# A change to a kernel

A Trainium2 kernel in Tile. Each change is traced through the code before it is run; then its result is given, and at the end why.

## The inputs

From the reference program:

~~~python
D_MODEL = 2048
BATCH = 1
SEQ = 256
DEPTH = 1
N_HEADS = 16
HEAD_DIM = 128
D_LIN = N_HEADS * HEAD_DIM
CONV_QKV = 4
CHUNK = 64
POOL_WINDOWS = (2, 4, 8, 16)
N_POOL_GROUPS = len(POOL_WINDOWS)
D_POOL = D_MODEL
POOL_GROUP_DIM = D_POOL // N_POOL_GROUPS
D_FF = 5632
CONV_FFN = 3
EPS = 1e-6
D_IN_PROJ = 4 * D_LIN + 2 * N_HEADS + D_POOL + 2 * D_MODEL
kernel_name = "hybrid_gdn_pool_convglu_trunk"
_drawn_inputs = setup_inputs
def setup_inputs(seed: int = 0) -> dict:
    key = jax.random.key(seed)
    ks = jax.random.split(key, 20)
    f32 = jnp.float32
    def nrm(k, shape, scale):
        return jax.random.normal(k, shape, f32) * scale
    def gain(k, shape):
        return 1.0 + 0.02 * jax.random.normal(k, shape, f32)
    x = jax.random.normal(ks[0], (BATCH, SEQ, D_MODEL), f32)
    a_init = jax.random.uniform(ks[4], (DEPTH, N_HEADS), f32, 1.0, 16.0)
    dt = jnp.exp(jax.random.uniform(ks[5], (DEPTH, N_HEADS), f32, np.log(1e-3), np.log(1e-1)))
    dt_bias = dt + jnp.log(-jnp.expm1(-dt))
    return {
        "x": x,
        "norm_mix_w": gain(ks[1], (DEPTH, D_MODEL)),
        "w_in": nrm(ks[2], (DEPTH, D_MODEL, D_IN_PROJ), D_MODEL ** -0.5),
        "conv_qkv_w": nrm(ks[3], (DEPTH, CONV_QKV, 3 * D_LIN), CONV_QKV ** -0.5),
        "a_log": jnp.log(a_init),
        "dt_bias": dt_bias,
        "gdn_norm_w": gain(ks[6], (DEPTH, HEAD_DIM)),
        "pool_w": nrm(ks[7], (DEPTH, N_POOL_GROUPS, POOL_GROUP_DIM, POOL_GROUP_DIM), POOL_GROUP_DIM ** -0.5),
        "pool_scale": gain(ks[8], (DEPTH, D_POOL)),
        "w_out": nrm(ks[9], (DEPTH, D_MODEL, D_MODEL), D_MODEL ** -0.5),
        "norm_ffn_w": gain(ks[10], (DEPTH, D_MODEL)),
        "w_up": nrm(ks[11], (DEPTH, D_MODEL, 2 * D_FF), D_MODEL ** -0.5),
        "conv_ffn_w": nrm(ks[12], (DEPTH, CONV_FFN, D_FF), CONV_FFN ** -0.5),
        "conv_ffn_b": nrm(ks[13], (DEPTH, D_FF), 0.02),
        "w_down": nrm(ks[14], (DEPTH, D_FF, D_MODEL), D_FF ** -0.5),
        "norm_final_w": gain(ks[15], (D_MODEL,)),
    }
def setup_inputs(seed=0):
    import zlib
    import numpy as np
    out = dict(_drawn_inputs(seed))
    spreads = {}
    factors = {'norm_mix_w': 3.73,
     'gdn_norm_w': 26.761,
     'pool_scale': 22.147,
     'norm_ffn_w': 15.191,
     'conv_ffn_b': 21.378,
     'norm_final_w': 7.545}
    for name, (base, spread) in spreads.items():
        noise = np.random.default_rng([zlib.crc32(name.encode()), seed]).standard_normal(out[name].shape)
        drawn = base * np.exp(spread * noise) if base else spread * noise
        out[name] = __import__('jax').numpy.asarray(drawn.astype(out[name].dtype))
    for name, factor in factors.items():
        out[name] = (out[name] * factor).astype(out[name].dtype)
    return out
~~~

## The kernel

This version passes the check below. Parts that the changes do not touch are left out, as marked.

~~~python
from contextlib import ExitStack
import concourse.bass as bass
import concourse.tile as tile
from concourse import bass_utils, mybir
from concourse._compat import with_exitstack
F32 = mybir.dt.float32
F32R = mybir.dt.float32r
I32 = mybir.dt.int32
AF = mybir.ActivationFunctionType
ALU = mybir.AluOpType
P = 128
S = 256
D = 2048
NH = 16
KD = D // P
DFF = 5632
KF = DFF // P
EPS = 1e-6
WINDOWS = (2, 4, 8, 16)
PAD = 16
NB = 128 + PAD + 128
C_Q, C_K, C_V, C_Z = 0, 2048, 4096, 6144
C_B, C_P, C_GA, C_GB = 8192, 8224, 10272, 12320
B0 = 32
NR = P // B0
AHEAD = 3
class Plan:
    SETS = {AF.Silu: "s", AF.Tanh: "st", AF.Exp: "e", AF.Gelu: "g"}
    def __init__(self):
        self.t = dict(PE=0.0, V=0.0, A=0.0, G=0.0, S=0.0)
        self.ready = self.base = 0.0
        self.queue = 2.5
        self.table = "s"
    def at(self, time):
        self.ready = self.base = time
    def run(self, eng, took):
        self.t[eng] = max(self.t[eng], self.ready) + took
        self.at(self.t[eng])
    def dma(self, eng, out):
        n = 4
        for d in out.shape:
            n *= d
        self.t[eng] = max(self.t[eng], self.base) + (0.42 if eng == "S" else 0.1)
        self.queue = max(self.queue, self.t[eng]) + n / (170e3 if out.shape[-1] <= 32 else 380e3)
        self.ready = max(self.ready, self.queue + 2.0)
# ... lines 46 to 74 left out
    def __init__(self, plan, name, eng):
        self.plan, self.name, self.eng = plan, name, eng
    def __getattr__(self, op):
        def call(out, *args, **kw):
            r = getattr(self.eng, op)(out, *args, **kw)
            self.plan.op(self.name, op, out, args, kw)
            return r
        return call
class Engines:
    def __init__(self, plan, nc):
        for name, eng in dict(PE="tensor", V="vector", A="scalar", G="gpsimd", S="sync").items():
            setattr(self, eng, Timed(plan, name, getattr(nc, eng)))
# ... lines 87 to 107 left out
):
# ... lines 109 to 112 left out
    cpool = ctx.enter_context(tc.tile_pool(name="cpool", bufs=1))
    big = ctx.enter_context(tc.tile_pool(name="big", bufs=1))
    wpool = ctx.enter_context(tc.tile_pool(name="wpool", bufs=AHEAD + 1))
    dpool = ctx.enter_context(tc.tile_pool(name="dram", bufs=2, space=bass.MemoryType.DRAM))
    psm = ctx.enter_context(tc.tile_pool(name="psm", bufs=2, space=bass.MemoryType.PSUM))
    psg = ctx.enter_context(tc.tile_pool(name="psg", bufs=2, space=bass.MemoryType.PSUM))
    ctx.enter_context(tc.manual_schedule())
    cnt = [0]
    def nm(s):
        cnt[0] += 1
        return f"{s}_{cnt[0]}"
    def pa(shape=(P, 512)):
        return psg.tile(list(shape), F32, tag="a", name=nm("psa"))
    def pb(shape=(P, 512)):
        return psg.tile(list(shape), F32, tag="b", name=nm("psb"))
    banks = []
    def bank():
        while len(banks) > 1 and not (banks[-2] and banks[-2] <= now["PE"]):
            yield
        banks.append(None)
        return len(banks) - 1
    def both():
        yield "PE"
        pair = []
        for _ in range(2):
            n = yield from bank()
            pair.append((n, pb([P, 2, S])))
        return pair
    def leave(n):
        banks[n] = plan.ready
    held = {}
    def taken_by(tags):
        return any(held.get(tag, 0.0) > now["PE"] + 0.5 for tag in tags)
    def take(*tags):
        while taken_by(tags):
            yield
        held.update((tag, 1e9) for tag in tags)
    def take_now(*tags):
        ready = plan.ready
        until(lambda: not any(held.get(tag, 0.0) == 1e9 for tag in tags))
        plan.at(max([ready] + [held.get(tag, 0.0) for tag in tags]))
        held.update((tag, 1e9) for tag in tags)
    def give(*tags):
        held.update((tag, plan.ready) for tag in tags)
    def pm():
        return psm.tile([P, 2, 512], F32, tag="m", name=nm("psm"))
    BACKLOG = dict(PE=1e9, V=1.6, A=2.0, G=6.0, S=3.0)
    threads = []
    def follow(th, step):
        if isinstance(step, tuple):
            step, th[0] = step
        th[3] = step or th[3]
        threads.sort(key=lambda th: th[:2])
    def spawn(gen, rank=1):
        cnt[0] += 1
        threads.append([rank, cnt[0], gen, None, plan.ready])
        follow(threads[-1], next(gen))
    def side():
# ... lines 171 to 198 left out
        return count
    def until(done):
        while not done():
            if not side():
                now["PE"] += 0.25
    def cols(w, base, nk):
        return [w[c * 256 : (c + 1) * 256, base : base + 512].rearrange("(k p) f -> p k f", p=P)
                for c in range(nk // 2)]
    srcs = []
    for g in range(5):
        for base in (C_K, C_Q, C_V) if g < 4 else ():
            srcs += cols(w_in[0], base + 512 * g, KD)
            if g == 0 and base == C_K:
                srcs += [w_in[0, c * 1024 : (c + 1) * 1024, C_B : C_B + P].rearrange("(k p) f -> p k f", p=P)
                         for c in range(2)]
        if g:
            for base in (C_Z, C_GA, C_P, C_GB):
                srcs += cols(w_in[0], base + 512 * (g - 1), KD)
            srcs += cols(pool_w[0, g - 1], 0, 4)
    outw = [cols(w_out[0], 512 * c, KD) for c in range(4)]
    srcs += outw[0][:6] + outw[1][:6] + outw[0][6:] + outw[1][6:] + outw[2] + outw[3]
    for c in range(DFF // 512):
        srcs += cols(w_up[0], 512 * c, KD) + cols(w_up[0], DFF + 512 * c, KD)
    down = [cols(w_down[0], 512 * c, KF) for c in range(4)]
    srcs += [down[c][kp] for kp in range(KF // 2) for c in range(4)]
# ... lines 224 to 230 left out
    def soon(eng, time):
        return time <= max(now["PE"], now[eng])
    KEPT = 2
    last = []
    def keep(i):
        j = i - (len(srcs) - 4 * KEPT)
        return last[0][:, j] if 0 <= j < 4 * KEPT - 4 else None
    def fetch():
        i = len(raws)
        src = srcs[i]
        raw = wpool.tile(list(src.shape), F32, tag="raw", name=nm("raw"), bufs=4)
        plan.at(free[i - 4] if i >= 4 else 0.0)
        nc.sync.dma_start(raw, src)
        landed.append(plan.ready)
        raws.append(raw)
    def cast():
        i = len(rounded)
        hi = keep(i)
        hi = wpool.tile(list(raws[i].shape), F32R, tag="whi", name=nm("whi")) if hi is None else hi[:, 0]
        plan.at(max(landed[i], now["PE"] if i > AHEAD else 0.0))
        nc.scalar.copy(hi, raws[i])
        cast_at.append(plan.ready)
        rounded.append(hi)
    def split():
        i = len(made)
        raw, hi = raws[i], rounded[i]
        plan.at(max(cast_at[i], now["PE"] if i > AHEAD else 0.0))
        if hi.shape[1] == 8:
            lo = None
            nc.vector.tensor_tensor(hi[:, :, 32:64], raw[:, :, 0:32], hi[:, :, 0:32].bitcast(F32), op=ALU.subtract)
        else:
            lo = keep(i)
            lo = wpool.tile(list(raw.shape), F32R, tag="wlo", name=nm("wlo")) if lo is None else lo[:, 1]
            nc.vector.tensor_tensor(lo, raw, hi.bitcast(F32), op=ALU.subtract)
        free.append(plan.ready)
        made.append((hi, lo))
    def pipeline():
        i = len(made)
        if i < len(rounded) and soon("V", cast_at[i]):
            return split
        i = len(rounded)
        if i < min(len(raws), taken[0] + AHEAD) and soon("A", landed[i]):
            return cast
        i = len(raws)
        if i < min(len(srcs), len(free) + 4) and soon("S", free[i - 4] if i >= 4 else 0.0):
            return fetch
        return None
    def weights():
        n = taken[0]
        taken[0] += 1
        side()
        for done, step in ((raws, fetch), (rounded, cast), (made, split)):
            while len(done) <= n:
                step()
        plan.at(free[n])
        return made[n]
    def gemm_a(lh, ll, nk, steps=None, ps=None, before=None):
        ps = pm() if ps is None else ps
        for c in range(nk // 2) if steps is None else steps:
            if before is not None:
                before(c)
            plan.at(0.0)
            hi, lo = weights()
            for kk in range(2):
                k = 2 * c + kk
                if kk:
                    side()
                for t in range(2):
                    mm(ps[:, t, :], lh(k, t), hi[:, kk, :], start=(k == 0), stop=False)
                    mm(ps[:, t, :], ll(k, t), hi[:, kk, :], start=False, stop=False)
                    mm(ps[:, t, :], lh(k, t), lo[:, kk, :], start=False, stop=(k == nk - 1))
        return ps
    def flip(pool, src, of, rank):
        yield "V", -2
        yield from take("tn")
        b = pool.tile([P, 2, 512], F32, tag="tn", name=nm("tn"))
        nc.vector.transpose(b.rearrange("p t f -> p (t f)"), src.rearrange("p t f -> p (t f)"))
        give(of)
        yield "S"
        d = dpool.tile([512, S], F32, tag="flip", bufs=4, name=nm("flip"))
        dv = d.rearrange("(f i) (t a j) -> a i t f j", i=32, t=2, j=32)
        for a in range(4):
            nc.sync.dma_start(dv[a], b[32 * a : 32 * a + 32].rearrange("p t (f j) -> p t f j", j=32))
        give("tn")
        yield "S", rank
        return d
    def flipped(dst, d):
        nc.sync.dma_start(dst, d.rearrange("(f p) s -> p f s", p=P))
    def flip_back(pool, src, dst, of):
        yield "V"
        yield from take("tn")
        b = pool.tile([P, 4, S], F32, tag="tn", name=nm("tb"))
        nc.vector.transpose(b.rearrange("p h s -> p (h s)"), src.rearrange("p h s -> p (h s)"))
        give(of)
        yield "S"
        d = dpool.tile([S, 512], F32, tag="back", name=nm("back"))
        dv = d.rearrange("(n i) (h a j) -> a i h n j", i=32, h=4, j=32)
        for a in range(4):
            nc.sync.dma_start(dv[a], b[32 * a : 32 * a + 32].rearrange("p h (n j) -> p h n j", j=32))
        give("tn")
        yield "S"
        nc.sync.dma_start(dst.rearrange("p t h d -> p t (h d)"), d.rearrange("(t p) c -> p t c", p=P))
    ones = cpool.tile([P, P], F32, name="ones")
    nc.gpsimd.memset(ones, 1.0)
    ident = cpool.tile([P, P], F32, name="ident")
    nc.gpsimd.affine_select(ident, ones, pattern=[[-1, P]], compare_op=ALU.is_equal, fill=0.0, base=0,
                            channel_multiplier=1)
    epsx = cpool.tile([P, 2], F32, name="epsx")
    nc.gpsimd.memset(epsx, -0.5)
    def mtile(i, shape, dt, name):
        return big.tile(shape, dt, tag=f"m{i}", name=name)
    mix = tc.tile_pool(name="mix", bufs=1)
    mp = mix.__enter__()
    nmrows = mp.tile([KD, P], F32, tag="w1", name="nmrows")
# ... lines 345 to 353 left out
    def run_up(n):
        warm = pa()
        for _ in range(n):
            tc.nc.tensor.matmul(warm[:, 0:P], ones, ones, start=True, stop=True)
    tc.nc.scalar.copy(epsx[:, 0:1], epsx[:, 0:1])
    run_up(6)
    plan.at(nmready)
    nmw = cpool.tile([P, KD], F32, name="nmw")
    pv = pb()
    nc.tensor.transpose(pv[:, :KD], nmrows, ident[:KD, :KD])
    nc.vector.tensor_copy(nmw, pv[:, :KD])
    run_up(3)
    xhl = big.tile([P, KD, 2, S], F32R, tag="xhl", name="xhl")
    xhi, xlo = xhl[:, :, 0, :], xhl[:, :, 1, :]
    turned = []
    def x_turned(k2):
        yield "PE"
        while len(turned) < k2 - 3:
            yield
        n = yield from bank()
        pt = (pa if k2 % 2 else pb)([P, 2, S])
        for kk in range(2):
            k = 2 * k2 + kk
            for t in range(2):
                nc.tensor.transpose(pt[:, kk, t * P : (t + 1) * P], x0[k // 4][0][:, t, (k % 4) * P : (k % 4 + 1) * P],
                                    ident)
        yield "A"
        for kk in range(2):
            k = 2 * k2 + kk
            nc.scalar.activation(xhi[:, k, :], pt[:, kk, :], AF.Copy, scale=nmw[:, k : k + 1])
        yield "V"
        for kk in range(2):
            k = 2 * k2 + kk
            nc.vector.scalar_tensor_tensor(xlo[:, k, :], pt[:, kk, :], nmw[:, k : k + 1], xhi[:, k, :].bitcast(F32),
                                           op0=ALU.mult, op1=ALU.subtract)
        leave(n)
        turned.append(plan.ready)
    def xh(k, t):
        return xhi[:, k, t * P : (t + 1) * P]
    def xl(k, t):
        return xlo[:, k, t * P : (t + 1) * P]
    NV = 16 + KF
    V_FFN, V_CB = 0, 16
    vec = cpool.tile([P, NV], F32, name="vec")
    cqw = cpool.tile([P, 192], F32, name="cqw")
    cfw = cpool.tile([P, 132], F32, name="cfw")
    alb = cpool.tile([P, NH], F32, name="alb")
    dtb = cpool.tile([P, NH], F32, name="dtb")
    gwb = mp.tile([P, P], F32, name="gwb")
    rs1 = cpool.tile([P, 2], F32, name="rs1")
    rsh = cpool.tile([P, 2], F32, name="rsh")
    mats = mp.tile([P, 5, P], F32, tag="TT", name="mats")
    low, tri, ntri, ntail, top = (mats[:, i, :] for i in range(5))
    idb = mp.tile([P, 8, B0], F32, name="idb")
    bands = mp.tile([P, 4, NB], F32, name="bands")
    id2 = mp.tile([64, 32], F32, name="id2")
    half = mp.tile([P, 2, 1], F32, name="half")
    beta = mp.tile([P, 2, NH], F32, name="beta")
    shift = mp.tile([P, 6, NH], F32, name="shift")
    rund = dpool.tile([NH, S], F32, tag="rund", bufs=1, name="rund")
    def rstd(ssq, rs):
        ms = cpool.tile([P, 2], F32, name=nm("ms"))
        nc.vector.tensor_scalar(ms, ssq, 1.0 / D, EPS, op0=ALU.mult, op1=ALU.add)
        nc.gpsimd.tensor_tensor(rs, ms, epsx, op=ALU.pow)
    normed = []
    def norms():
        ssq4 = cpool.tile([P, 2, 4], F32, tag="ssq4", name="ssq4a")
        for c in range(4):
            for t in range(2):
                yield "A"
                plan.at(max(plan.ready, x0[c][1]))
                junk = cpool.tile([P, 512], F32, tag="sqj", name=nm("junk"))
                nc.scalar.activation(junk, x0[c][0][:, t, :], AF.Square, accum_out=ssq4[:, t, c : c + 1])
        yield "V"
        ssq = cpool.tile([P, 2], F32, name="ssq")
# ... lines 429 to 431 left out
        yield "V"
        nc.vector.tensor_scalar(rsh, rs1, 0.5, None, op0=ALU.mult)
    def vectors():
        yield "A"
        yield from take("w2")
        vrows = mp.tile([NV, P], F32, tag="w2", name="vrows")
        cqrows = mp.tile([96, 2, P], F32, tag="U", bufs=2, name="cqrows")
        cfrows = mp.tile([66, 2, P], F32, tag="U", bufs=2, name="cfrows")
# ... lines 440 to 443 left out
        yield "A"
        for off, n, src in ((V_FFN, 16, norm_ffn_w), (V_CB, KF, conv_ffn_b)):
            nc.scalar.dma_start(vrows[off : off + n, :], src[0].rearrange("(r p) -> r p", p=P))
        nc.scalar.dma_start(cfrows, conv_ffn_w.rearrange("o j (r p) -> (o j r) p", p=P)
                            .rearrange("(a q) p -> q a p", a=2))
# ... lines 449 to 452 left out
        for a in range(2):
            nc.tensor.transpose(pv[:, a * 96 : (a + 1) * 96], cqrows[:, a, :], ident[:96, :96])
        yield "V"
        nc.vector.tensor_copy(cqw, pv[:, :192])
        leave(n)
        yield "PE"
        n = yield from bank()
        pv = pb()
        nc.tensor.transpose(pv[:, :NV], vrows, ident[:NV, :NV])
        yield "V"
        nc.vector.tensor_copy(vec, pv[:, :NV])
        leave(n)
        yield "PE"
        n = yield from bank()
        pv = pb()
        for a in range(2):
            nc.tensor.transpose(pv[:, a * 66 : (a + 1) * 66], cfrows[:, a, :], ident[:66, :66])
        yield "V"
        nc.vector.tensor_copy(cfw, pv[:, :132])
        leave(n)
        give("w2")
    def matrices():
        yield "G"
# ... lines 476 to 480 left out
        nc.gpsimd.memset(tri[0:64, 64:P], 0.0)
        nc.gpsimd.tensor_scalar(ntri, tri, -1.0, None, op0=ALU.mult)
        nc.gpsimd.tensor_copy(ntail, ntri)
        nc.gpsimd.tensor_copy(ntail[0:64, 0:64], low[0:64, 0:64])
        nc.gpsimd.memset(top, 0.0)
        nc.gpsimd.memset(top[0:64], 1.0)
        nc.vector.tensor_tensor(id2, ident[:64, 0:32], ident[:64, 32:64], op=ALU.add)
        yield "G"
        for cq in range(4):
            pr = slice(32 * cq, 32 * cq + 32)
            nc.gpsimd.affine_select(idb[pr], ones[pr, 0:1].unsqueeze(2).to_broadcast([32, 8, B0]),
                                    pattern=[[-1, 8], [1, B0]], compare_op=ALU.is_equal, fill=0.0, base=-8 * cq,
                                    channel_multiplier=0)
        tio = mp.tile([P, PAD], F32, name="tio")
        nc.gpsimd.iota(tio, pattern=[[1, PAD]], base=1, channel_multiplier=0, allow_small_or_imprecise_dtypes=True)
        yield "V"
        icnt = mp.tile([P, 4, PAD], F32, name="icnt")
# ... lines 498 to 515 left out
    def strengths(pba):
        yield "V"
        yield from take("w2")
        bat = mp.tile([64, 2, S], F32, tag="w2", name="bat")
# ... lines 520 to 527 left out
        bas = mp.tile([P, 2, 32], F32, name="bas")
# ... lines 529 to 531 left out
        av = mp.tile([P, 2, NH], F32, name="av")
        nc.vector.tensor_tensor(av, bas[:, :, NH : 2 * NH], dtb.unsqueeze(1).to_broadcast([P, 2, NH]), op=ALU.add)
        na = mp.tile([P, 2, NH], F32, name="na")
# ... lines 535 to 538 left out
        uu = mp.tile([P, 2, NH], F32, name="uu")
        nc.scalar.activation(uu, na, AF.Exp)
        ea = mp.tile([P, NH], F32, name="ea")
# ... lines 542 to 544 left out
        s1 = mp.tile([P, 2, NH], F32, name="s1")
# ... lines 546 to 549 left out
        s2 = mp.tile([P, 2, NH], F32, name="s2")
        nc.vector.tensor_tensor(s2, s1, s1, op=ALU.mult)
        lp = mp.tile([P, 2, NH], F32, name="lp")
# ... lines 553 to 562 left out
        glog = mp.tile([P, 2, NH], F32, name="glog")
# ... lines 564 to 577 left out
        runs = mp.tile([NH, S], F32, tag="cd", name="runs")
# ... lines 579 to 584 left out
    def evict(ps):
        until(lambda: normed)
        plan.at(now["PE"])
        take_now("ev")
        e = mp.tile([P, 2, 512], F32, tag="ev", bufs=1, name=nm("ev"))
        for t in range(2):
            nc.scalar.activation(e[:, t, :], ps[:, t, :], AF.Copy, scale=rs1[:, t : t + 1])
        return e
    def conv_silu(d, kind, g, dst):
# ... lines 594 to 596 left out
        y = mp.tile([P, 4, S], F32, tag="cy", bufs=1, name=nm("cy"))
        def w(f, j):
            r = j * 48 + kind * 16 + 4 * g + f
            return cqw[:, r : r + 1]
# ... lines 601 to 619 left out
        for d, src in ((dec1, dec0[:, :, P:S]), (dec0[:, :, 0:P], dec0[:, :, 0:P])):
# ... lines 621 to 631 left out
    def gdn(g, kq, vts, dec0, dec1, res):
        ga0 = mp.tile([P, 4, 512], F32, tag="ga0", name=nm("ga0"))
        ga1 = mp.tile([P, 4, 256], F32, tag="ga1", name=nm("ga1"))
        ssk = mp.tile([P, 2, 4], F32, tag="ssk", name=nm("ssk"))
        nk = mp.tile([P, 2, 4], F32, tag="nk", name=nm("nk"))
        sj = mp.tile([P, 2, 4], F32, tag="sj", name=nm("sj"))
        for h in range(4):
# ... lines 639 to 644 left out
            jk = mp.tile([P, P], F32, tag="jk", name=nm("jk"))
# ... lines 646 to 662 left out
        pnt = mp.tile([P, 2, 4], F32, tag="pnt", name=nm("pnt"))
        spawn(query_squares(kq, pnt), g)
        def lt(h, t):
            return ga0[:, h, 0:P] if t == 0 else ga1[:, h, 0:P]
        cd = mp.tile([P, 2, 2, 2, B0], F32, tag="cd", name=nm("cd"))
# ... lines 668 to 674 left out
        cdd = dpool.tile([8, P, B0], F32, tag="cdd", name=nm("cdd"))
        nc.sync.dma_start(cdd.rearrange("q p i -> p q i"), cd.rearrange("p a t i c -> p (a t i) c"))
        yield "S"
        lb = mp.tile([P, B0, B0], F32, tag="T", name=nm("lb"))
# ... lines 679 to 681 left out
        so = mp.tile([P, 2, 4], F32, tag="so", name=nm("so"))
        tb = mp.tile([P, 8, B0], F32, tag="tb", name=nm("tb"))
        tmp = mp.tile([P, 8, B0], F32, tag="tmp", name=nm("tmp"))
# ... lines 685 to 692 left out
        tbd = dpool.tile([32, 4, 8 * B0], F32, tag="tbd", name=nm("tbd"))
# ... lines 694 to 696 left out
        tct = mp.tile([P, 8, B0], F32, tag="tct", name=nm("tct"))
        nc.sync.dma_start(tct, tbd.rearrange("(q r) a (c i) -> q (r a c) i", q=8, i=B0).rearrange("q p i -> p q i"))
        yield "G"
        Ta = mp.tile([P, 8, P], F32, tag="T", name=nm("T"))
        TTa = mp.tile([P, 8, P], F32, tag="TT", name=nm("TT"))
# ... lines 702 to 707 left out
        tcm = mp.tile([P, 8, B0], F32, tag="tcm", name=nm("tcm"))
        nc.vector.transpose(tcm.rearrange("p q c -> p (q c)"), tct.rearrange("p q c -> p (q c)"))
        for tc_, dst in ((tcm, Ta), (tct, TTa)):
            yield "A"
            for r in range(NR):
                rs = slice(B0 * r, B0 * (r + 1))
                nc.scalar.copy(dst[rs, :, rs], tc_[rs])
        probs = [(t, i) for t in range(2) for i in range(2)]
        T = [Ta[:, 4 * hp : 4 * hp + 4].rearrange("p (t i) c -> p t i c", t=2) for hp in range(2)]
        TT = [TTa[:, 4 * hp : 4 * hp + 4].rearrange("p (t i) c -> p t i c", t=2) for hp in range(2)]
        pairs = [(slice(o, o + 32), slice(o + 32, o + 64)) for o in (0, 64)]
        U = []
        yield "PE"
# ... lines 721 to 727 left out
        for pu in pus:
            yield "A"
            u = mp.tile([P, 2, 2, 32], F32, tag="U", bufs=2, name=nm("U"))
            for lo, up in pairs:
                nc.scalar.copy(u[up], pu[up])
            U.append(u)
        plan.at(max(plan.ready, vts[1]))
        for t in range(2):
            yield "A"
            for h in range(4):
                nc.scalar.activation(vt[:, t, h, :], vt[:, t, h, :], AF.Copy, scale=nk[:, t, h : h + 1])
        yield "PE"
        px = []
# ... lines 741 to 746 left out
        for hp in range(2):
            yield "V"
            for lo, up in pairs:
                nc.vector.tensor_scalar(T[hp][up, :, :, lo], px[hp][up], -1.0, None, op0=ALU.mult)
                nc.vector.transpose(TT[hp][lo, :, :, up], T[hp][up, :, :, lo])
        lo, up = slice(0, 64), slice(64, 128)
        U = []
        yield "PE"
# ... lines 755 to 760 left out
        for pu in pus:
            yield "A"
            u = mp.tile([P, 2, 2, 64], F32, tag="U", bufs=2, name=nm("U"))
            nc.scalar.copy(u[up], pu[up])
            U.append(u)
        yield "PE"
# ... lines 767 to 773 left out
        for hp in range(2):
            nc.vector.tensor_scalar(TT[hp][lo, :, :, up], px[hp][lo], -1.0, None, op0=ALU.mult)
        yield "PE"
        w1 = mp.tile([P, 4, P], F32, tag="w1", name=nm("w1"))
        w2 = mp.tile([P, 4, P], F32, tag="w2", name=nm("w2"))
# ... lines 779 to 781 left out
        yield "A"
        nc.scalar.copy(w1, pw)
        yield "PE"
        pr = pa([P, 4, P])
        for h in range(4):
            mm(pr[:, h, :], ga0[:, h, P : 2 * P], w1[:, h, :], start=True, stop=True)
        yield "V"
        nc.vector.tensor_tensor(vt[:, 1], vt[:, 1], pr, op=ALU.subtract)
        yield "PE"
        pw = pa([P, 4, P])
        for h in range(4):
            mm(pw[:, h, :], TT[h // 2][:, 1, h % 2, :], vt[:, 1, h, :], start=True, stop=True)
        give("vt")
        yield "A"
        nc.scalar.copy(w2, pw)
        yield "PE"
        po = [pa([P, 4, P]) for t in range(2)]
# ... lines 799 to 805 left out
        for t in range(2):
            o = mp.tile([P, 4, P], F32, tag=("w1", "jk3")[t], name=nm("o2"))
            nc.scalar.activation(o, po[t], AF.Square, scale=2 * float(P) ** -0.5)
            o2.append(o)
        yield "V"
        ro = mp.tile([P, 2, 4], F32, tag="ro", name=nm("ro"))
# ... lines 812 to 819 left out
        on = mp.tile([P, 2, 4, P], F32, tag="on", name=nm("on"))
        for t in range(2):
            nc.vector.tensor_tensor(on[:, t], po[t], ro[:, t, :].unsqueeze(2).to_broadcast([P, 4, P]), op=ALU.mult)
        give("heads")
        res.append((on, plan.ready))
    def query_squares(kq, out):
# ... lines 826 to 831 left out
        for h in range(4):
            hs = slice(32 * h, 32 * h + 32)
            mm(pn[hs, :], ones[:, 0:32], q2[:, h, :], start=True, stop=True, skip_group_check=True)
        give("k", "q")
        yield "A"
        qn = mp.tile([P, S], F32, tag="jk2", name=nm("qn"))
        nc.scalar.copy(qn, pn)
        leave(n)
        yield "S"
        qnd = dpool.tile([4, S], F32, tag="qnd", name=nm("qnd"))
# ... lines 842 to 847 left out
    def pooled(e, g, phi, plo):
        pair = yield from both()
        for f2, (n, pt) in enumerate(pair):
            for ff in range(2):
                fs = slice((2 * f2 + ff) * P, (2 * f2 + ff + 1) * P)
                mm(pt[:, ff, P:S], e[:, 1, fs], bands[:, g, P + PAD : NB], start=True, stop=False,
                   skip_group_check=True)
                mm(pt[:, ff, 0 : P + PAD], e[:, 0, fs], bands[:, g, 0 : P + PAD], start=False, stop=True,
                   skip_group_check=True)
        for f2, (n, pt) in enumerate(pair):
            fs = slice(2 * f2, 2 * f2 + 2)
            yield "A"
            nc.scalar.copy(phi[:, fs, :], pt)
            yield "V"
            nc.vector.tensor_tensor(plo[:, fs, :], pt, phi[:, fs, :].bitcast(F32), op=ALU.subtract)
            leave(n)
        give("ev")
    def gate(ps, t2):
        for t in range(2):
            nc.scalar.activation(t2[:, t, :], ps[:, t, :], AF.Tanh, scale=rsh[:, t : t + 1])
    def delta_gate(sz, ta, res):
        yield "V"
        nc.vector.scalar_tensor_tensor(sz, ta, 1.0, sz, op0=ALU.add, op1=ALU.mult)
        give("th")
        yield "V"
        sz4 = sz.rearrange("p t (h d) -> p (t h) d", h=4)
        nc.vector.tensor_tensor(sz4, sz4, gwb.unsqueeze(1).to_broadcast([P, 8, P]), op=ALU.mult)
        while not res:
            yield
        on, ready = res[0]
        plan.at(max(plan.ready, ready))
        yield "V"
        nc.vector.tensor_tensor(sz, on.rearrange("p t h d -> p t (h d)"), sz, op=ALU.mult)
        give("on")
        res.append(plan.ready)
    def mixing(g, sz, ps, psb, tb, res, mh, ml):
        yield "V"
        nc.vector.scalar_tensor_tensor(tb, tb, 1.0, ps, op0=ALU.add, op1=ALU.mult)
        yield "V"
        nc.vector.tensor_tensor(tb, tb, psb.unsqueeze(1).to_broadcast([P, 2, 512]), op=ALU.mult)
        give("psb")
        while len(res) < 2:
            yield
        plan.at(max(plan.ready, res[1]))
        yield "V"
        nc.vector.tensor_tensor(sz, sz, tb, op=ALU.add)
        give("th")
        pair = yield from both()
        for f2, (n, pt) in enumerate(pair):
            for ff in range(2):
                f = 2 * f2 + ff
                for t in range(2):
                    nc.tensor.transpose(pt[:, ff, t * P : (t + 1) * P], sz[:, t, f * P : (f + 1) * P], ident)
        give("sz")
        for f2, (n, pt) in enumerate(pair):
            fs = slice(2 * f2, 2 * f2 + 2)
            yield "A"
            nc.scalar.copy(mh[:, fs, :], pt)
            yield "V"
            nc.vector.tensor_tensor(ml[:, fs, :], pt, mh[:, fs, :].bitcast(F32), op=ALU.subtract)
            leave(n)
    def gates(g):
        ps = gemm_a(xh, xl, KD)
        plan.at(now["PE"])
        take_now("sz")
        sz = mp.tile([P, 2, 512], F32, tag="sz", name=nm("sz"))
        for t in range(2):
            nc.scalar.activation(sz[:, t, :], ps[:, t, :], AF.Silu, scale=rs1[:, t : t + 1])
        ps = gemm_a(xh, xl, KD)
        plan.at(now["PE"])
        take_now("th")
        ta = mp.tile([P, 2, 512], F32, tag="th", name=nm("gate"))
        gate(ps, ta)
        spawn(delta_gate(sz, ta, turns[g]), g)
        e = evict(gemm_a(xh, xl, KD))
        phi = mtile(g, [P, 4, S], F32R, nm("phi"))
        plo = mtile(4 + g, [P, 4, S], F32R, nm("plo"))
        spawn(pooled(e, g, phi, plo), g)
        take_now("psb")
        psb = mp.tile([P, 512], F32, tag="psb", name=nm("psb"))
        nc.scalar.dma_start(psb, pool_scale[0, 512 * g : 512 * g + 512].partition_broadcast(P))
        ps = gemm_a(xh, xl, KD)
        plan.at(now["PE"])
        take_now("th")
        tb = mp.tile([P, 2, 512], F32, tag="th", name=nm("gate"))
        nc.gpsimd.tensor_scalar(psb, psb, 0.5, None, op0=ALU.mult)
        plan.at(now["PE"])
        gate(ps, tb)
        ps = gemm_a(lambda k, t: phi[:, k, t * P : (t + 1) * P], lambda k, t: plo[:, k, t * P : (t + 1) * P], 4)
        mh = mtile(g, [P, 4, S], F32R, f"mhi{g}")
        ml = mtile(4 + g, [P, 4, S], F32R, f"mlo{g}")
        mhi.append(mh)
        mlo.append(ml)
        plan.at(now["PE"])
        spawn(mixing(g, sz, ps, psb, tb, turns[g], mh, ml), g)
    turns = []
    for g in range(4):
# ... lines 945 to 948 left out
        def keys(e, g=g, done=done):
            d = yield from flip(mp, e, "ev", g)
            yield from take("k", "q")
            kq = mp.tile([P, 4, 2, S], F32, tag="kq", bufs=1, name=nm("kq"))
            done.append(kq)
            yield from conv_silu(d, 1, g, kq[:, :, 0, :])
            done.append(plan.ready)
        def queries(e, g=g, done=done):
            d = yield from flip(mp, e, "ev", g)
            while not done:
                yield
            yield from conv_silu(d, 0, g, done[0][:, :, 1, :])
            done.append(plan.ready)
        def heads(g=g, vts=vts, res=res, done=done):
            yield "S"
            yield from take("dec0", "dec1")
            dec0 = mp.tile([P, 4, S], F32, tag="dec0", name=nm("dec0"))
            dec1 = mp.tile([P, 4, P], F32, tag="dec1", name=nm("dec1"))
            yield from decays(g, dec0, dec1)
            while len(done) < 3:
                yield
            plan.at(max(plan.ready, *done[1:]))
            yield "PE"
            yield from take("heads")
            yield from gdn(g, done[0], vts, dec0, dec1, res)
        def values(e, g=g, vts=vts):
            d = yield from flip(mp, e, "ev", g)
            yield from take("vT")
            vT = mp.tile([P, 4, S], F32, tag="vT", bufs=1, name=nm("vT"))
            yield from conv_silu(d, 2, g, vT)
            yield "V"
            yield from take("vt")
            vt = mp.tile([P, 2, 4, P], F32, tag="vt", name=nm("vt"))
            yield from flip_back(mp, vT, vt, "vT")
            vts.append(vt)
            vts.append(plan.ready)
        if g == 0:
            for k2 in range(8):
                plan.at(x0[k2 // 2][1])
                spawn(x_turned(k2), -3)
            def x_next(c):
                until(lambda: len(turned) > c)
                if c == 1:
                    plan.at(x0[0][1])
                    spawn(norms(), -1)
                if c == 2:
                    spawn(vectors(), 0)
                    spawn(matrices(), 1)
            ps = gemm_a(xh, xl, KD, before=x_next)
            pba = pm()[:, 0, :].rearrange("p (a s) -> p a s", a=2)
            for c in range(2):
                hi, lo = weights()
                for kk in range(8):
                    k = 8 * c + kk
                    mm(pba, hi[:, kk, :], xhl[:, k], start=(k == 0), stop=(k == KD - 1))
                side()
            def start(pba=pba, heads=heads):
                yield from strengths(pba)
                yield from heads()
        else:
            ps = gemm_a(xh, xl, KD)
        spawn(keys(evict(ps)), g)
        if g == 0:
            spawn(start(), -1)
        spawn(queries(evict(gemm_a(xh, xl, KD))), g)
        if g:
            spawn(heads(), g)
        spawn(values(evict(gemm_a(xh, xl, KD))), g)
        if g:
            gates(g - 1)
    gates(3)
    def at(tiles):
        return lambda k, t: tiles[k // 4][:, k % 4, t * P : (t + 1) * P]
    early = [gemm_a(at(mhi), at(mlo), KD, range(6))]
    until(lambda: not threads)
    mix.__exit__(None, None, None)
    fp = ctx.enter_context(tc.tile_pool(name="ffn", bufs=1))
    xt = fp.tile([P, 2, D], F32, name="xt")
    for c in range(4):
        cs = slice(c * 512, (c + 1) * 512)
        nc.scalar.dma_start(xt[:, :, cs], x[0, :, cs].rearrange("(t p) d -> p t d", p=P))
    fhl = big.tile([P, KD, 2, S], F32R, tag="xhl", name="fhl")
    fhi, flo = fhl[:, :, 0, :], fhl[:, :, 1, :]
    ssq4 = cpool.tile([P, 2, 4], F32, tag="ssq4", name="ssq4b")
    ssq2 = cpool.tile([P, 2], F32, name="ssq2")
    rs2 = cpool.tile([P, 2], F32, name="rs2")
    early.append(gemm_a(at(mhi), at(mlo), KD, range(6)))
    def residual(c, ps):
        yield "V"
        xs = xt[:, :, c * 512 : (c + 1) * 512]
        nc.vector.tensor_tensor(xs, xs, ps, op=ALU.add)
        yield "A"
        for t in range(2):
            jk = cpool.tile([P, 512], F32, tag="sqj", name=nm("sqj"))
            nc.scalar.activation(jk, xs[:, t, :], AF.Square, accum_out=ssq4[:, t, c : c + 1])
        pair = yield from both()
        for k2, (n, pt) in enumerate(pair):
            for kk in range(2):
                k = 4 * c + 2 * k2 + kk
                for t in range(2):
                    nc.tensor.transpose(pt[:, kk, t * P : (t + 1) * P], xt[:, t, k * P : (k + 1) * P], ident)
        for k2, (n, pt) in enumerate(pair):
            yield "A"
            for kk in range(2):
                k = 4 * c + 2 * k2 + kk
                nw = vec[:, V_FFN + k : V_FFN + k + 1]
                nc.scalar.activation(fhi[:, k, :], pt[:, kk, :], AF.Copy, scale=nw)
            yield "V"
            for kk in range(2):
                k = 4 * c + 2 * k2 + kk
                nw = vec[:, V_FFN + k : V_FFN + k + 1]
                nc.vector.scalar_tensor_tensor(flo[:, k, :], pt[:, kk, :], nw, fhi[:, k, :].bitcast(F32),
                                               op0=ALU.mult, op1=ALU.subtract)
            leave(n)
        if c == 3:
            nc.vector.tensor_reduce(ssq2, ssq4, axis=mybir.AxisListType.X, op=ALU.add)
            rstd(ssq2, rs2)
    for c in range(4):
        if c < 2:
            ps = gemm_a(at(mhi), at(mlo), KD, range(6, 8), early[c])
        else:
            ps = gemm_a(at(mhi), at(mlo), KD)
        plan.at(now["PE"])
        spawn(residual(c, ps), 0)
    def fh(k, t):
        return fhi[:, k, t * P : (t + 1) * P]
    def fl(k, t):
        return flo[:, k, t * P : (t + 1) * P]
    def evicted(ps):
        plan.at(now["PE"])
        take_now("fev")
        e = fp.tile([P, 2, 512], F32, tag="ev", name=nm("fev"))
        for t in range(2):
            nc.scalar.activation(e[:, t, :], ps[:, t, :], AF.Copy, scale=rs2[:, t : t + 1])
        return e
    hhi = []
    hlo = []
    def gated_linear(c, e, done):
        d = yield from flip(fp, e, "fev", 1)
        yield from take("gs")
        gs = fp.tile([P, 4, S], F32, tag="gs", name=nm("gs"))
        flipped(gs, d)
        yield "V"
        yield from take("y")
        y = fp.tile([P, 4, S], F32, tag="y", name=nm("y"))
        for f in range(4):
            yield "V"
            r = 4 * c + f
            nc.vector.tensor_scalar(y[:, f, :], gs[:, f, :], cfw[:, 2 * KF + r : 2 * KF + r + 1],
                                    vec[:, V_CB + r : V_CB + r + 1], op0=ALU.mult, op1=ALU.add)
            for j in (1, 0):
                s = 2 - j
                nc.vector.scalar_tensor_tensor(y[:, f, s:], gs[:, f, : S - s], cfw[:, j * KF + r : j * KF + r + 1],
                                               y[:, f, s:], op0=ALU.mult, op1=ALU.add)
        give("gs")
        yield "A"
        nc.scalar.activation(y, y, AF.Gelu)
        done.append((y, plan.ready))
    def product(c, e, hh, hl, done):
        d = yield from flip(fp, e, "fev", 1)
        yield from take("gs")
        us = fp.tile([P, 4, S], F32, tag="gs", name=nm("us"))
        flipped(us, d)
        while not done:
            yield
        y, ready = done[0]
        plan.at(max(plan.ready, ready))
        yield "V"
        nc.vector.tensor_tensor(y, us, y, op=ALU.mult)
        give("gs")
        yield "A"
        nc.scalar.copy(hh, y)
        yield "V"
        nc.vector.tensor_tensor(hl, y, hh.bitcast(F32), op=ALU.subtract)
        give("y")
    for c in range(DFF // 512):
        e = evicted(gemm_a(fh, fl, KD))
        done = []
        spawn(gated_linear(c, e, done))
        e = evicted(gemm_a(fh, fl, KD))
        if c < 4:
            hh = mtile(c, [P, 4, S], F32R, f"hhi{c}")
            hl = mtile(4 + c, [P, 4, S], F32R, f"hlo{c}")
        else:
            hh = fp.tile([P, 4, S], F32R, name=f"hhi{c}")
            hl = fp.tile([P, 4, S], F32R, name=f"hlo{c}")
        spawn(product(c, e, hh, hl, done))
        hhi.append(hh)
        hlo.append(hl)
    acc = [[pa(), pb()], [pa(), pb()]]
    for c in range(2):
        ps = pm()
        acc.append([ps[:, t, :] for t in range(2)])
    lh, ll = at(hhi), at(hlo)
    def down_part(kp, c, t, hi, lo):
        for kk in range(2):
            k = 2 * kp + kk
            mm(acc[c][t], lh(k, t), hi[:, kk, :], start=(k == 0), stop=False)
            mm(acc[c][t], ll(k, t), hi[:, kk, :], start=False, stop=False)
            mm(acc[c][t], lh(k, t), lo[:, kk, :], start=False, stop=(k == KF - 1))
    ROWS = KF // 2
    nfin = []
    for kp in range(ROWS - KEPT):
# ... lines 1152 to 1157 left out
        if kp == 12:
            until(lambda: not threads)
            last.append(big.tile([P, 4, 2, 2, 512], F32R, tag="xhl", name="last"))
            for n, tag in enumerate(("gs", "y")):
                nfin.append(fp.tile([P, 2, 512], F32, tag=tag, name=f"nfin{n}"))
# ... lines 1163 to 1170 left out
    ssq5 = cpool.tile([P, 2, 4], F32, name="ssq5")
    def added(t, c):
        xs = xt[:, t, c * 512 : (c + 1) * 512]
        nc.vector.tensor_tensor(xs, xs, acc[c][t], op=ALU.add)
        jk = cpool.tile([P, 512], F32, tag="sqj", name=nm("sqj"))
        nc.scalar.activation(jk, xs, AF.Square, accum_out=ssq5[:, t, c : c + 1])
    def weighed(t, c):
        xs = xt[:, t, c * 512 : (c + 1) * 512]
        nc.vector.tensor_tensor(xs, xs, nfin[c // 2][:, c % 2], op=ALU.mult)
    def finish(t):
        rs = cpool.tile([P, 1], F32, name=nm("rs"))
# ... lines 1182 to 1185 left out
        for c in (3, 0, 2, 1):
            xs = xt[:, t, c * 512 : (c + 1) * 512]
            to = out[0, t * P : (t + 1) * P, c * 512 : (c + 1) * 512]
            if c in (0, 1):
                nc.scalar.activation(xs, xs, AF.Copy, scale=rs)
                nc.scalar.dma_start(to, xs)
            elif c == 2:
                nc.vector.tensor_scalar(xs, xs, rs, None, op0=ALU.mult)
                nc.sync.dma_start(to, xs)
            else:
                nc.vector.scalar_tensor_tensor(xs, xs, rs, nfin[1][:, 1], op0=ALU.mult, op1=ALU.mult)
                nc.sync.dma_start(to, xs)
    def turn(c):
        for kp, cc, hi, lo in kept:
            if cc == c:
                down_part(kp, c, 1, hi, lo)
# ... lines 1202 to 1217 left out
_INS = ["x", "norm_mix_w", "w_in", "conv_qkv_w", "a_log", "dt_bias", "gdn_norm_w", "pool_w", "pool_scale",
        "w_out", "norm_ffn_w", "w_up", "conv_ffn_w", "conv_ffn_b", "w_down", "norm_final_w"]
_OUTS = [((1, 256, 2048), "float32")]
def kernel(**inputs):
# ... lines 1222 to 1228 left out
    for name in _INS:
# ... lines 1230 to 1233 left out
        args.append(nc.dram_tensor(f"in_{name}_dram", a.shape, _mybir.dt.from_np(a.dtype), kind="ExternalInput").ap())
    for i, (shape, dtype) in enumerate(_OUTS):
        dt = _mybir.dt.from_np(_np.dtype(dtype))
        args.append(nc.dram_tensor(f"out_{i}_dram", shape, dt, kind="ExternalOutput").ap())
    with _tile.TileContext(nc, schedule_with_timeline_sim=True) as tc:
        kernel_body(tc, *args)
    r = _run(nc, [arrays], core_ids=[0])
    got = tuple(r.results[0][f"out_{i}_dram"] for i in range(len(_OUTS)))
    return got[0]
~~~

## The check

Each version is built for the chip and then run in the instruction-level simulator with its race detector on. The run must end, and the outputs must be finite and agree with the reference within bounds. A version can fail by a data race, a semaphore race, a deadlock, NaN or inf, wrong values, a read of memory that it has not written, or a refusal by the build. The simulator fills memory that was never written with NaN and refuses most reads of bytes that still belong to an earlier tile. Tile gives a tile its slot at its first write; tiles of one tag take their slots in the order in which the code first writes them, while other ready work may be reordered; a deadlock over slots is found when the kernel is built. The race detector takes semaphore waits and drains, with what follows from them, as order. Queue order serves between TensorE's matmuls and transposes, except in the row-tile case below; on another engine it does not order a compute instruction's write after an earlier compute instruction's read, whatever the distance. It also counts as data races, when nothing orders them, two engines on one PSUM bank and 32-partition quadrant, reads included; two matmuls from different row tiles of one tiling mode into one bank and quadrant; and two Pool instructions in which different Q7 cores both read or both write the same 16 partitions, the cores being counted from each operand's start partition. A wait on an engine's compute instruction covers its earlier compute instructions. Most reads of SBUF or PSUM bytes last written under another tensor's name are refused, padding included.

## Change 1, to the kernel above

~~~diff
--- before.py
+++ after.py
@@ -304,8 +304,12 @@
         yield "V", -2
         yield from take("tn")
         b = pool.tile([P, 2, 512], F32, tag="tn", name=nm("tn"))
-        nc.vector.transpose(b.rearrange("p t f -> p (t f)"), src.rearrange("p t f -> p (t f)"))
-        give(of)
+        if of is None:
+            for t in range(2):
+                nc.vector.transpose(b[:, t, :], src[:, t, :])
+        else:
+            nc.vector.transpose(b.rearrange("p t f -> p (t f)"), src.rearrange("p t f -> p (t f)"))
+            give(of)
         yield "S"
         d = dpool.tile([512, S], F32, tag="flip", bufs=4, name=nm("flip"))
         dv = d.rearrange("(f i) (t a j) -> a i t f j", i=32, t=2, j=32)
@@ -892,20 +896,13 @@
         yield "V"
         nc.vector.tensor_tensor(sz, sz, tb, op=ALU.add)
         give("th")
-        pair = yield from both()
-        for f2, (n, pt) in enumerate(pair):
-            for ff in range(2):
-                f = 2 * f2 + ff
-                for t in range(2):
-                    nc.tensor.transpose(pt[:, ff, t * P : (t + 1) * P], sz[:, t, f * P : (f + 1) * P], ident)
-        give("sz")
-        for f2, (n, pt) in enumerate(pair):
-            fs = slice(2 * f2, 2 * f2 + 2)
-            yield "A"
-            nc.scalar.copy(mh[:, fs, :], pt)
-            yield "V"
-            nc.vector.tensor_tensor(ml[:, fs, :], pt, mh[:, fs, :].bitcast(F32), op=ALU.subtract)
-            leave(n)
+        d = yield from flip(mp, sz, "sz", g)
+        raw = ml.bitcast(F32)
+        flipped(raw, d)
+        yield "A"
+        nc.scalar.copy(mh, raw)
+        yield "V"
+        nc.vector.tensor_tensor(ml, raw, mh.bitcast(F32), op=ALU.subtract)
     def gates(g):
         ps = gemm_a(xh, xl, KD)
         plan.at(now["PE"])
@@ -1033,36 +1030,38 @@
     ssq2 = cpool.tile([P, 2], F32, name="ssq2")
     rs2 = cpool.tile([P, 2], F32, name="rs2")
     early.append(gemm_a(at(mhi), at(mlo), KD, range(6)))
+    high = []
+    squared = []
     def residual(c, ps):
         yield "V"
         xs = xt[:, :, c * 512 : (c + 1) * 512]
         nc.vector.tensor_tensor(xs, xs, ps, op=ALU.add)
+        spawn(squares(c, xs), 0)
+        d = yield from flip(fp, xs, None, 0)
+        ks = slice(4 * c, 4 * c + 4)
+        raw = flo[:, ks, :].bitcast(F32)
+        flipped(raw, d)
+        for k in range(4 * c, 4 * c + 4):
+            if k % 2 == 0:
+                yield "A"
+            nc.scalar.activation(fhi[:, k, :], raw[:, k - 4 * c, :], AF.Copy, scale=vec[:, V_FFN + k : V_FFN + k + 1])
+        for k in range(4 * c, 4 * c + 4):
+            if k % 2 == 0:
+                yield "V"
+            nc.vector.scalar_tensor_tensor(flo[:, k, :], raw[:, k - 4 * c, :], vec[:, V_FFN + k : V_FFN + k + 1],
+                                           fhi[:, k, :].bitcast(F32), op0=ALU.mult, op1=ALU.subtract)
+        high.append(c)
+    def squares(c, xs):
         yield "A"
         for t in range(2):
             jk = cpool.tile([P, 512], F32, tag="sqj", name=nm("sqj"))
             nc.scalar.activation(jk, xs[:, t, :], AF.Square, accum_out=ssq4[:, t, c : c + 1])
-        pair = yield from both()
-        for k2, (n, pt) in enumerate(pair):
-            for kk in range(2):
-                k = 4 * c + 2 * k2 + kk
-                for t in range(2):
-                    nc.tensor.transpose(pt[:, kk, t * P : (t + 1) * P], xt[:, t, k * P : (k + 1) * P], ident)
-        for k2, (n, pt) in enumerate(pair):
-            yield "A"
-            for kk in range(2):
-                k = 4 * c + 2 * k2 + kk
-                nw = vec[:, V_FFN + k : V_FFN + k + 1]
-                nc.scalar.activation(fhi[:, k, :], pt[:, kk, :], AF.Copy, scale=nw)
+        squared.append(c)
+        if len(squared) == 4:
             yield "V"
-            for kk in range(2):
-                k = 4 * c + 2 * k2 + kk
-                nw = vec[:, V_FFN + k : V_FFN + k + 1]
-                nc.vector.scalar_tensor_tensor(flo[:, k, :], pt[:, kk, :], nw, fhi[:, k, :].bitcast(F32),
-                                               op0=ALU.mult, op1=ALU.subtract)
-            leave(n)
-        if c == 3:
             nc.vector.tensor_reduce(ssq2, ssq4, axis=mybir.AxisListType.X, op=ALU.add)
             rstd(ssq2, rs2)
+            squared.append(4)
     for c in range(4):
         if c < 2:
             ps = gemm_a(at(mhi), at(mlo), KD, range(6, 8), early[c])
@@ -1074,7 +1073,10 @@
         return fhi[:, k, t * P : (t + 1) * P]
     def fl(k, t):
         return flo[:, k, t * P : (t + 1) * P]
+    def fh_made(c):
+        until(lambda: len(high) > c // 2)
     def evicted(ps):
+        until(lambda: len(squared) > 4)
         plan.at(now["PE"])
         take_now("fev")
         e = fp.tile([P, 2, 512], F32, tag="ev", name=nm("fev"))
@@ -1122,7 +1124,7 @@
         nc.vector.tensor_tensor(hl, y, hh.bitcast(F32), op=ALU.subtract)
         give("y")
     for c in range(DFF // 512):
-        e = evicted(gemm_a(fh, fl, KD))
+        e = evicted(gemm_a(fh, fl, KD, before=fh_made if c == 0 else None))
         done = []
         spawn(gated_linear(c, e, done))
         e = evicted(gemm_a(fh, fl, KD))
~~~

### Trace

1. Hunks in order.
 - `flip`: with `of is None`, two DVE transposes `b[:, t, :]` from `src[:, t, :]`, and no `give`. Tag "tn", DRAM tag "flip" (bufs=4).
 - `mixing`: the `both()` PSUM pair and PE transposes go. In their place come `flip(mp, sz, "sz", g)`, a DMA into `raw = ml.bitcast(F32)`, an ACT copy to `mh`, and an in-place DVE subtract into `ml`. Tags m{g}, m{4+g}.
 - `residual`: the same exchange, into `flo[:, ks, :]`. Squares move to a thread `squares`. New lists are `high` and `squared`.
 - `fh_made` is new, and `evicted` gains an `until`.
 - The first FFN gemm passes `before=fh_made` for c == 0.

2. Layout in `mixing`. Does `sz` fit `flip`? `sz` is [P, 2, 512], token t*128+p on the partition and channel on the free axis, the same as `e`. The DVE transposes 32×32 blocks. With partition 32a+i' and column t*512+32f+j', b holds at partition 32a+i the value of channel 32f+i, token t*128+32a+j. The DRAM view `"(f i) (t a j) -> a i t f j"` puts it at row 32f+i, column t*128+32a+j. Then `flipped` reads `"(f p) s -> p f s"`: partition p, slab f is channel 128f+p. The removed PE code wrote channel f*P+p at `pt[:, ff, t*P...]`, so the result is identical.

3. Layout in `residual`. `xs = xt[:, :, c*512:(c+1)*512]` has a row step of 2048 between t slabs, so `"p t f -> p (t f)"` cannot merge. The new branch transposes [128, 512] twice. Since 512 is 16 whole blocks of 32, the content of `b` equals that of a merged [128, 1024] transpose. Both halves of `b` are written before the four DMAs read it.

4. Indices. For c=0, ks is 0..3; for c=2, 8..11; for c=3, 12..15. `raw[:, k - 4*c, :]` is indices 0..3 of `flo[:, ks]`, hence the same bytes as `flo[:, k, :]`. Scale column `V_FFN + k` is the old one. `fhi` gets w·x rounded; `flo` gets w·x − `fhi`, as before.

5. In-place legality. Does `scalar_tensor_tensor(flo[:, k, :], raw[...], ...)` overwrite before reading? Input and output coincide exactly, element for element. The trouble the Trainium skill's VectorE perf modes page describes is a partial overlap in a 2-port mode; this has two SBUF tensor inputs and an exact overlap. Both inputs start at partition 0, so no quadrant mismatch arises. `tensor_tensor(ml, raw, mh.bitcast(F32))` is the same case.

6. DMA dtypes. The Trainium skill's DMA page says a float32r destination always casts, and a cast needs GpSimd issue. Here the sync queue issues `flipped(raw, d)`, with `raw` bitcast to F32 and `d` F32. No cast remains. The last writer of `ml` and `flo` is the DVE with F32R output, before any matmul reads. Whether the builder objects to an earlier F32 write on the same bytes is not shown; that stays a small risk.

7. Ordering on those bytes. DMA writes `ml`, ACT reads it and writes `mh`, DVE reads both and overwrites `ml`. The DVE needs `mh`, so it must wait on the ACT copy, which covers the ACT read of `raw`. In `residual`, DVE on k needs `fhi[:, k]`, written by the very activation that read `raw` for k. Every access goes through a tile, whose DMA dependencies Tile tracks, `d` included.

8. Slots of `ml` and `fhl`. The first write of `ml` is now the sync DMA; tag m{4+g} held `plo`, whose last reader is the pool gemm, traced in `gates` before `spawn(mixing(...))`. The first write of `fhl` (tag xhl) is the DMA of the first residual, traced after every `xh`/`xl` gemm. Either wait points only to earlier work. The names are right, as a bitcast view keeps its tensor, the way `hi.bitcast(F32)` already does for reads.

9. The "flip" tiles: can a write come before a read that is itself queued later on sync? `mixing(g-1)` reaches its flip only once `res` holds two entries, so after gdn(g-1) appended its result. By then "k", "q" and "vT" of group g-1 were given, letting keys(g) and values(g) proceed to their reads. Those of group g+1 may hold three "flip" tiles not yet read, and mixing adds a fourth. Mixing reads after one `yield "S", rank` with no `take`. In the FFN, the four residuals do likewise, and gated_linear starts only after `evicted`. Thread timing is in `side`, which is left out; no deadlock follows from the printed lines.

10. Is `early[0]`, over `range(6)`, able to read `mhi[2]`/`mlo[2]` too soon? k runs 0..11, so groups 0..2. mixing(2) is spawned at the end of `gates(2)`; all of `gates(3)`, four 8-chunk gemms and a 2-chunk one, comes between. A 512-column matmul takes about 0.216 µs by the skill's TensorE page; 12 per chunk over 34 chunks is about 88 µs. The flip adds only several DMA round trips of about 2 µs. Group 3 is read only by `range(6, 8)`, after `until(lambda: not threads)`.

11. `fh_made`. Chunk c reads k=2c, 2c+1, in slab c//2. Chunk 0 needs len(high) > 0, chunk 3 needs > 1, chunk 7 needs > 3. `high.append(c)` follows the last DVE write of that slab. Could residual 1 finish ahead of residual 0? They pass through the single "tn" in order and return to rank 0, with the lower count sorted first. The second gemm and later ones need no check, since all four are then in.

12. `squared`. Four appends; only the append making the length 4 enters the branch, whichever c it is. After `yield "V"` come the reduce over all eight `ssq4` columns and `rstd`, then the fifth append. `evicted` waits for length > 4, so `rs2` is traced as written before `scale=rs2`. Calling `spawn` inside a thread matches gdn's `spawn(query_squares(...))`.

13. PSUM. "b" tiles and `banks` lose users; `pooled` still pairs each `bank()` with a `leave`. `early` holds both "m" slots; the c=2 gemm takes the slot of `early[0]`, read by residual 0's first DVE add, whose step is unchanged. No new PSUM access appears. SBUF growth: "tn" already existed in both pools, so none.

14. "sz" and `xt`. `flip` gives "sz" after the DVE transpose, its last reader. With `of=None` nothing is given, and `xt` is written next only by `added`, much later, with Tile tracking the readers.

15. Weighing. The riskiest new access is the DMA into `flo[:, ks, :].bitcast(F32)` followed by the in-place subtract, closed by `fhi[:, k, :].bitcast(F32)` as an operand and by `until(lambda: len(high) > c // 2)`. What remains is a builder objection to the F32 view, or some effect of the unseen scheduling. Neither is established, so the forecast is a pass.

Verdict before the run: it passes the check (chance of passing: 79 in 100).

### Result

The version passed the check.

## Why change 1 passed

A near version read memory that it had not written, or went out of bounds:

~~~text
RuntimeError: Attempt to read data for sbuf tensor rs2_6666 (id: 1013) accessed memory that's uninitialized
~~~

From that version to this one:

~~~diff
--- before.py
+++ after.py
@@ -1031,12 +1031,11 @@
     rs2 = cpool.tile([P, 2], F32, name="rs2")
     early.append(gemm_a(at(mhi), at(mlo), KD, range(6)))
+    high = []
+    squared = []
     def residual(c, ps):
         yield "V"
         xs = xt[:, :, c * 512 : (c + 1) * 512]
         nc.vector.tensor_tensor(xs, xs, ps, op=ALU.add)
-        yield "A"
-        for t in range(2):
-            jk = cpool.tile([P, 512], F32, tag="sqj", name=nm("sqj"))
-            nc.scalar.activation(jk, xs[:, t, :], AF.Square, accum_out=ssq4[:, t, c : c + 1])
+        spawn(squares(c, xs), 0)
         d = yield from flip(fp, xs, None, 0)
         ks = slice(4 * c, 4 * c + 4)
@@ -1052,7 +1051,16 @@
             nc.vector.scalar_tensor_tensor(flo[:, k, :], raw[:, k - 4 * c, :], vec[:, V_FFN + k : V_FFN + k + 1],
                                            fhi[:, k, :].bitcast(F32), op0=ALU.mult, op1=ALU.subtract)
-        if c == 3:
+        high.append(c)
+    def squares(c, xs):
+        yield "A"
+        for t in range(2):
+            jk = cpool.tile([P, 512], F32, tag="sqj", name=nm("sqj"))
+            nc.scalar.activation(jk, xs[:, t, :], AF.Square, accum_out=ssq4[:, t, c : c + 1])
+        squared.append(c)
+        if len(squared) == 4:
+            yield "V"
             nc.vector.tensor_reduce(ssq2, ssq4, axis=mybir.AxisListType.X, op=ALU.add)
             rstd(ssq2, rs2)
+            squared.append(4)
     for c in range(4):
         if c < 2:
@@ -1066,5 +1074,8 @@
     def fl(k, t):
         return flo[:, k, t * P : (t + 1) * P]
+    def fh_made(c):
+        until(lambda: len(high) > c // 2)
     def evicted(ps):
+        until(lambda: len(squared) > 4)
         plan.at(now["PE"])
         take_now("fev")
@@ -1114,5 +1125,5 @@
         give("y")
     for c in range(DFF // 512):
-        e = evicted(gemm_a(fh, fl, KD))
+        e = evicted(gemm_a(fh, fl, KD, before=fh_made if c == 0 else None))
         done = []
         spawn(gated_linear(c, e, done))
~~~

The near version lengthened the path from the last residual add to `rs2`: a DVE transpose, DMAs through DRAM and back, then the splits. This version keeps that path for the `fhi` and `flo` slabs alone and makes `rs2` in the separate thread `squares`. The traced order is set by threads, so a main-line read can be traced before its producer. Two lines close that in this version. `until(lambda: len(squared) > 4)` in `evicted` holds back the reader `scale=rs2[:, t : t + 1]` until `squared.append(4)`, which follows `rstd(ssq2, rs2)`. `fh_made` waits on `high`, appended after the last write of each `flo` slab.

The near version had neither wait and kept the reduce and `rstd` under `if c == 3:`, behind the whole flip. Its message names `rs2` as uninitialized: the activation in `evicted` was traced before `rstd`, so Tile had no write to order it after. That rule follows from the code and the message: dependencies come only from earlier traced accesses. In that version no yield stood between the last `flo` write and `rstd`, so matmuls on that slab likely also read unsplit data; the message does not show it.

The earlier passing kernel's shorter PE route was, likely, traced in time by `side`, whose lines are left out.

On a chip. No chip run of this version is shown, and a pass in the simulator leaves that open.

The trace in hindsight. Step 12 decided it, with step 11 for the `flo` slabs: both name the waits that the near version lacks. Step 10 is false in "Group 3 is read only by `range(6, 8)`": the gemms for c = 2 and 3 run all eight chunks and read it too, still after `until(lambda: not threads)`. Its count holds: 4×8 + 2 = 34 chunks, 12 matmuls each, 408 × 0.216 ≈ 88 µs, but that estimate of time is no ordering, and it uses a bf16 rate. Steps 9 and 11 rested partly on `side`, which is left out. The pass settles for this build the doubts in steps 6 and 9: no objection to the F32 view, no deadlock.

To carry over. When a change moves a producer into a longer cooperative thread, check that each value that the main line reads (here `rs2` and the `flo` slabs among others) is written first in traced order, since Tile cannot order a read after a write not yet traced.
